# A change to a kernel

A Trainium2 kernel in raw Bass. Each change is traced through the code before it is run; then its result is given, and at the end why.

## The inputs

From the reference program:

~~~python
D_MODEL = 1024
BATCH = 1
SEQ = 256
DEPTH = 2
N_META = 16
BLOCK = 128
MLA_HEADS = 4
Q_LORA = 256
KV_LORA = 256
QK_NOPE = 128
QK_ROPE = 64
QK_HEAD = QK_NOPE + QK_ROPE
V_HEAD = 128
MLA_WIDTH = MLA_HEADS * V_HEAD
RET_HEADS = 4
RET_HEAD = 128
RET_WIDTH = RET_HEADS * RET_HEAD
MIX_WIDTH = MLA_WIDTH + RET_WIDTH
IN_SIZES = (Q_LORA, KV_LORA, QK_ROPE, RET_WIDTH, RET_WIDTH, RET_WIDTH, RET_WIDTH)
N_IN = sum(IN_SIZES)
D_FF = -(-(8 * D_MODEL) // (3 * 256)) * 256
ROPE_BASE = 10000.0
EPS = 1e-6
NEG_INF = -1e30
GRID_W = 64
CTX_LEN = 256
N_MIXERS = 3
N_POOL_LAYERS = len(range(0, DEPTH, N_MIXERS))
N_DIFF_LAYERS = len(range(1, DEPTH, N_MIXERS))
N_NAT_LAYERS = len(range(2, DEPTH, N_MIXERS))
D_FF_2 = ((8 * D_MODEL // 3 + 255) // 256) * 256
N_MOD = 9
POOL_WINDOWS = (2, 4, 8, 16)
POOL_GROUPS = len(POOL_WINDOWS)
POOL_GW = D_MODEL // POOL_GROUPS
DIFF_HEADS = 8
DIFF_HD = D_MODEL // DIFF_HEADS // 2
NAT_HEADS = 16
NAT_HD = D_MODEL // NAT_HEADS
def setup_inputs(seed=0):
    out = dict(first_inputs(seed))
    for name, value in second_inputs(seed + 1).items():
        if name != "x":
            out[name + "_2"] = value
    return out
def setup_inputs(seed=0):
    import zlib
    import numpy as np
    out = dict(_drawn_inputs(seed))
    spreads = {}
    factors = {'q_a_norm_g': 4.433,
     'q_norm_g': 4.878,
     'k_norm_g': 4.316,
     'mla_out_norm_g': 3.22,
     'ret_norm_g': 5.916,
     'ret_norm_b': 5.604,
     'ffn_norm_g': 3.307,
     'ada_b_2': 6.915,
     'pool_scale_2': 23.113,
     'diff_lam_2': 6.103,
     'diff_subln_g_2': 200.0,
     'ctx_2': 3.047,
     'norm_g_2': 4.728,
     'ffn_w_in_2': 2.729,
     'ffn_w_out_2': 2.731}
    for name, (base, spread) in spreads.items():
        noise = np.random.default_rng([zlib.crc32(name.encode()), seed]).standard_normal(out[name].shape)
        drawn = base * np.exp(spread * noise) if base else spread * noise
        out[name] = __import__('jax').numpy.asarray(drawn.astype(out[name].dtype))
    for name, factor in factors.items():
        out[name] = (out[name] * factor).astype(out[name].dtype)
    return out
~~~

## The kernel

This version passes the check below. Parts that the changes do not touch are left out, as marked.

~~~python
from contextlib import ExitStack
import numpy as np
import concourse.bass as bass
from concourse import mybir
F32 = mybir.dt.float32
F32R = mybir.dt.float32r
ALU = mybir.AluOpType
ACT = mybir.ActivationFunctionType
AX = mybir.AxisListType
P = 128
D = 1024
KT = D // P
# ... lines 13 to 17 left out
HEADS = 4
# ... lines 19 to 57 left out
C_ID, C_ONES, C_SEL0, C_SEL1, C_PM, C_PR, C_PD, C_MASK, C_CENTRE, C_CM = 0, 128, 896, 897, 256, 384, 512, 640, 768, 898
# ... lines 59 to 63 left out
NC_ = C_EPS + 2
M_NORM, M_LAT, M_Q, M_K, M_RET, M_MLA, NCOL = 0, 16, 22, 34, 46, 58, 70
def constant_tables():
# ... lines 67 to 80 left out
    t[:, C_MASK:C_MASK + P] = np.where(i[None, :] > i[:, None], np.float32(NEG), 0.0)
# ... lines 82 to 108 left out
def build(nc, dram, out):
    ctx = ExitStack()
    with ctx:
# ... lines 112 to 133 left out
        tab = sb("tab", [P, NC_])
# ... lines 135 to 152 left out
        with ExitStack() as mix1:
# ... lines 154 to 159 left out
            krp = sb("krp", [P, HEADS, T1], F32, mix1)
            qf = sb("qf", [P, 6, T1], F32, mix1)
# ... lines 162 to 168 left out
        kf = lat
# ... lines 170 to 178 left out
        mo = [qf[:, :, :].rearrange("p a n -> p (a n)")[:, 512 * q:512 * (q + 1)] for q in range(3)]
        mosq = [(krp if q == 0 else kf)[:, :, :].rearrange("p a n -> p (a n)")[:, 512 * (q % 2):512 * (q % 2) + 512] for q in range(3)]
# ... lines 181 to 194 left out
        gpt = ctx.enter_context(nc.psum_tensor("gpt", [P, 4, 512], F32))
# ... lines 196 to 198 left out
        mb = [mbt[:, i, :] for i in range(4)]
# ... lines 200 to 228 left out
        mla_s, mla_ss, mla_mean, mla_rcol, mla_f, mla_y, scale_ready = (sem(n) for n in (
            "mla_s", "mla_ss", "mla_mean", "mla_rcol", "mla_f", "mla_y", "scale_ready"))
# ... lines 231 to 253 left out
        ident = tab[:, C_ID:C_ID + P]
        ones = tab[:, C_ONES:C_ONES + P]
        sel = [tab[:, C_SEL0:C_SEL0 + 1], tab[:, C_SEL1:C_SEL1 + 1]]
        eps = tab[:, C_EPS:C_EPS + 1]
# ... lines 258 to 322 left out
        RO = [gflat[2], gflat[3]]
# ... lines 324 to 346 left out
        def rope1(k):
# ... lines 348 to 351 left out
            return qf[:, 4 + k - 9, :], C_PM, C_CM, C_SM
# ... lines 353 to 376 left out
        def _(sp):
# ... lines 378 to 384 left out
            sp.dma_start(tab[:, 0:C_CM], dram["tab"][:, 0:C_CM]).then_inc(tab_in, 16)
# ... lines 386 to 388 left out
            def rest(i):
                a = slice(REST[i], REST[i + 1])
                sp.dma_start(tab[:, a], dram["tab"][:, a]).then_inc(rest_in, 16)
# ... lines 392 to 458 left out
        def _(pool):
            nc.gpsimd.memset(mhalf[:, :], -0.5).then_inc(half_ready, 1)
            pool.wait_ge(half_ready, 1)
            def load_ada(f):
                for ph in range(4):
# ... lines 464 to 466 left out
                    def pair(i, count):
# ... lines 468 to 472 left out
                    with pool.Fori(0, PAIRS[ph] - 1) as i:
                        pair(i, n)
                    pair(PAIRS[ph] - 1, final)
# ... lines 476 to 483 left out
            def rope(r0, k, item, n, ra, ready):
# ... lines 485 to 488 left out
                nc.gpsimd.tensor_tensor(ra[:, k % 2, :], tile, tab[:, cc:cc + n], ALU.mult).then_inc(rot_c, 1)
# ... lines 490 to 503 left out
            for L in range(DEPTH):
# ... lines 505 to 528 left out
                if L == DEPTH - 1:
                    pool.wait_ge(cs_mean, 1)
                    c = slice(M_CTX, M_CTX + 2)
# ... lines 532 to 549 left out
            def o_power(g):
                pool.wait_ge(o_mean, g + 1)
                c = slice(M_O + 4 * g, M_O + 4 * g + 4)
# ... lines 553 to 562 left out
        def _(pe):
# ... lines 564 to 581 left out
            def norm_rows(ni):
                tt = token_tiles(NORMS[ni][1])
                pe.wait_ge(rcol_ready, chain(ni) + 1)
                for j, (t0, c0, size) in enumerate(tt):
                    last = mm(mb[1][:, t0 + c0:t0 + c0 + size], rcol[:, j:j + 1].to_broadcast([P, P]), ident[:, c0:c0 + size],
                              start=True, stop=True)
                last.then_inc(row_ready, 1)
            def keep_clock(n, bank, x=None):
                x = tab[:, 0:T1] if x is None else x
# ... lines 591 to 610 left out
            def context_rows():
                pe.wait_ge(cs_rcol, 1)
                for j in range(2):
                    last = mm(mb[3][:, j * P:(j + 1) * P], rcol[:, M_CTX + j:M_CTX + j + 1].to_broadcast([P, P]), ident,
# ... lines 615 to 632 left out
            def half_rows(ni, c):
                pe.wait_ge(hrcol_ready, half_chain(ni, c) + 1)
                for j in range(2):
                    last = mm(mb[1 + 2 * c][:, j * P:(j + 1) * P], rcol[:, 2 * c + j:2 * c + j + 1].to_broadcast([P, P]), ident,
                              start=True, stop=True)
                last.then_inc(hrow_ready, 1)
            def gemm_half(p, b, kt, banks, hi, lo, c, done, at=None, between=None):
# ... lines 640 to 642 left out
                a = slice(c * SEQ, (c + 1) * SEQ)
# ... lines 644 to 651 left out
            def gemm_part(b, hi, lo, c, ks, ready, r0, done=False):
                a = slice(c * SEQ, (c + 1) * SEQ)
# ... lines 654 to 741 left out
            def xn(ni, n):
                a = slice(XN_AT[ni], XN_AT[ni] + n)
                return (lambda k: xn_hi[:, k, a]), (lambda k: xn_lo[:, k, a])
            def mid(f, n):
                a = slice(MID_AT[f], MID_AT[f] + n)
# ... lines 747 to 785 left out
            def perm(r0, k, item, n, ready, bank):
# ... lines 787 to 790 left out
                mm(bank[:, 0:n], tab[:, cp:cp + P], tile, start=True, stop=True).then_inc(perm_ready, 1)
            def layer1(L):
# ... lines 793 to 800 left out
                def v_turn(r):
                    for j, (t0, tn_) in enumerate(MTOK if r else TOK):
                        for h in range(HEADS):
                            o, z = VT[j][0:tn_, h * P:(h + 1) * P], zv[:, h, t0:t0 + tn_]
                            if r:
                                last = nc.tensor.transpose(o, z, ident)
                            else:
                                last = mm(o, z, tab[:, C_CENTRE:C_CENTRE + P], start=True, stop=True)
# ... lines 809 to 827 left out
                def rows(bank, c, tt, step):
                    for j, (t0, c0, size) in enumerate(tt):
                        r = rcol[:, c + j * step:c + j * step + 1].to_broadcast([P, P])
                        last = mm(bank[:, t0 + c0:t0 + c0 + size], r, ident[:, c0:c0 + size], start=True, stop=True)
# ... lines 832 to 869 left out
                def r_pv(h):
# ... lines 871 to 873 left out
                    else:
                        pe.wait_ge(evac_done, done_at(base + S_RV + 1))
                    for j, (t0, tn_) in enumerate(TOK):
                        last = mm(RO[h % 2][:, t0:T1], v_ret[0:tn_, j, h * P:(h + 1) * P],
                                  ret_p[0:tn_, h % 2, RET_AT[j]:RET_AT[j] + T1 - t0], start=(j == 0), stop=(j == 2))
                    last.then_inc(rpv_done, 1)
                def gate(m, ks, thin=None):
                    tile_gemm(T_RG + m, 4 if m == 0 else 0, KT, hi, lo, ks, thin)
                def q_thin(k):
                    for i in range(2 * k, 2 * k + 2):
                        q, h = i // HEADS, i % HEADS
                        if q not in m_tiles(L):
                            continue
                        t0, tn_ = MTOK[q]
                        last = mm(mb[1][0:tn_, i:i + 1], qsq[:, h, t0:t0 + tn_], ones[:, 0:1], start=True, stop=True)
                        if i == 11:
                            last.then_inc(q_col, 1)
                def k_thin(k):
                    for i in range(2 * k, 2 * k + 2):
                        t0 = TT1[i // HEADS][0]
                        last = mm(mb[0][:, i:i + 1], ksq[:, i % HEADS, t0:t0 + P], ones[:, 0:1], start=True, stop=True)
                        if i == 11:
                            last.then_inc(k_col, 1)
                def r_thin(k):
                    for i in range(2 * k - 4, 2 * k - 2) if k >= 2 else ():
                        t0 = TT1[i // HEADS][0]
                        last = mm(RO[0][:, i:i + 1], sqb[:, i % HEADS, t0:t0 + P], ones[:, 0:1], start=True, stop=True)
                        if i == 11:
                            last.then_inc(ret_col, 1)
                first, second = range(0, KT // 2), range(KT // 2, KT)
                tile_gemm(T_KPE, 0, KT, hi, lo)
                pe.wait_ge(lat_t, L * 4 + 4)
                pe.wait_ge(late_scale, 4 * L + 4)
                v_turn(0)
                pe.wait_ge(lat_ready, L * 4 + LORA_T)
                for m in range(4):
                    q_gemm(T_Q + m, KT + m * LORA_T)
                r_scores(0)
                perm(L * ROPES1, 8, rope1(8), T1, lambda e: e.wait_ge(kpe_ready, 2 * L + 2), ROT2[0])
                for m in range(2):
                    q_gemm(T_Q + 4 + m, m * LORA_T)
                r_scores(1)
                pe.wait_ge(lat_ready, L * 4 + 4)
                kv_gemm(0, 4)
                r_pv(0)
                kv_gemm(1, 8)
                r_scores(2)
                r_pv(1)
                kv_gemm(2, 12)
                for k in (9, 10):
                    perm(L * ROPES1, k, rope1(k), T1, lambda e, k=k: e.wait_ge(qr_gain, L * 2 + k - 8), ROT2[k % 2])
                r_scores(3)
                kv_gemm(3, 0)
                r_pv(2)
                pe.wait_ge(rot_s, L * ROPES1 + 11)
                pe.wait_ge(qk_sq, L * 19 + 11)
                def qk_thin(k):
                    if k < 6:
                        q_thin(k)
                        return
                    pe.wait_ge(qk_sq, L * 19 + 19)
                    k_thin(k - 6)
                gate(0, first, qk_thin)
                r_pv(3)
                gate(0, second, qk_thin)
                gate(1, first, lambda k: k_thin(k + 2))
                wait_evac(pe, L, T_KV + 7)
                pe.wait_ge(rp_ready, L * HEADS + 4)
                pe.wait_ge(q_mean, L + 1)
                v_turn(1)
                gate(1, second)
                pe.wait_ge(k_rcol, L + 1)
                pe.wait_ge(v_ready, L * 6 + 6)
                for h in range(HEADS):
                    rows(mb[h], M_K + h, TT1, 4).then_inc(k_row, 1)
                pe.wait_ge(osq_ready, L * HEADS + 4)
                gate(2, range(KT), r_thin)
                def ret_rows(hs):
                    for h in hs:
                        rows(gflat[(h + 2) % 4], M_RET + h, TT1, 4).then_inc(ret_row, 1)
# ... lines 954 to 965 stand in the diff
                    pe.wait_ge(mla_exp, turn_of(L, q) + 1)
                    for j in range(q + 1):
                        t0, ks = MTOK[j]
                        for h in range(HEADS):
                            last = nc.tensor.transpose(mb[2 if q == 0 else j][0:ks, h * tn_:(h + 1) * tn_],
                                                       prob[q][0:tn_, h, t0:t0 + ks], ident[0:tn_, 0:tn_])
                    last.then_inc(mla_turn, 1)
                def m_pv(q):
                    tn_ = MTOK[q][1]
                    pe.wait_ge(mla_pt, turn_of(L, q) + 1)
                    for h in range(HEADS):
                        for j in range(q + 1):
                            ks = MTOK[j][1]
                            last = mm(MO[q][0:tn_, h * P:(h + 1) * P], turned[q][j][0:ks, h * tn_:(h + 1) * tn_],
                                      v_ret[0:ks, j, h * P:(h + 1) * P], start=(j == 0), stop=(j == q))
                    last.then_inc(mla_o, 1)
                def mo_turn(q):
                    tn_ = MTOK[q][1]
                    pe.wait_ge(mla_y, turn_of(L, q) + 1)
                    for h in range(HEADS):
                        last = nc.tensor.transpose(MO_T[q][h // 2][:, h * tn_:(h + 1) * tn_], mo[q][0:tn_, h * P:(h + 1) * P],
                                                   ident[0:tn_, 0:tn_])
                    last.then_inc(mla_ot, 1)
                pe.wait_ge(an_ready, L + 1)
                pe.wait_ge(rope_done, L * ROPES1 + 11)
                m_scores(2)
                gate(3, range(KT))
                pe.wait_ge(ret_rcol, L + 1)
                ret_rows((0, 1))
                wait_evac(pe, L, T_RG + 2)
                wait_evac(pe, L, T_RG + 3)
                ret_rows((2, 3))
                pe.wait_ge(ret_v, L * 4 + 2)
                if L == 0:
                    m_scores(0)
                m_scores(1)
                m_turn(2)
                c0, n = OUT_TOK[L]
                def hi(k):
                    at = (MO_AT if k < HEADS else Y_AT)[L] + c0
                    return (cn_hi if k < HEADS else xn_hi)[:, k, at:at + n]
                def lo(k):
                    at = (MO_AT if k < HEADS else Y_AT)[L] + c0
                    return (cn_lo if k < HEADS else xn_lo)[:, k, at:at + n]
                def out_part(b, ks):
                    s = 2 * (pl + S_OUT // 2) + b
                    pe.wait_ge(lo_ready, done_at(s))
                    pe.wait_ge(evac_done, free_at(s))
                    for k in ks:
                        if k >= HEADS and b == 0:
                            pe.wait_ge(y_ready, L * HEADS + k - HEADS + 1)
                        for m in range(2):
                            o = gp[b][m][:, 0:n]
                            j = m * KT + k
                            mm(o, w_hi[b][:, j, :], hi(k), start=(k == HEADS), stop=False)
                            mm(o, w_hi[b][:, j, :], lo(k), start=False, stop=False)
                            last = mm(o, w_lo[b][:, j, :], hi(k), start=False, stop=False)
                    return last
                def out_tokens(b, q):
                    first = MTOK[2][0] - c0
                    a = slice(0, n) if b == 1 else slice(first, n) if q == 2 else slice(0, first)
                    for k in range(HEADS):
                        if b == 0:
                            pe.wait_ge(mo_lo, HEADS * turn_of(L, q) + k + 1)
                        for m in range(2):
                            o = gp[b][m][:, a]
                            j = m * KT + k
                            mm(o, w_hi[b][:, j, :], hi(k)[:, a], start=False, stop=False)
                            mm(o, w_hi[b][:, j, :], lo(k)[:, a], start=False, stop=False)
                            last = mm(o, w_lo[b][:, j, :], hi(k)[:, a], start=False, stop=(q == 1 and k == HEADS - 1))
                    return last
                out_part(0, (4, 5))
                m_pv(2)
                if L == 0:
                    m_turn(0)
                m_turn(1)
                out_part(0, (6,))
                if L == 0:
                    m_pv(0)
                m_pv(1)
# ... lines 1046 to 1063 left out
            def mix_in(c, g):
# ... lines 1065 to 1070 left out
                for j in range(2):
                    o = gflat[g][:, j * SEQ:(j + 1) * SEQ]
                    a = slice(c * SEQ + j * P, c * SEQ + (j + 1) * P)
                    for k in range(2):
                        t = slice(4 * (g % 2) + 2 * k, 4 * (g % 2) + 2 * k + 2)
# ... lines 1076 to 1081 left out
            def mix_out(c, g):
                pe.wait_ge(z_ready, 4 * c + g + 1)
                for m in range(2):
                    for j in range(2):
                        t0 = j * (SEQ - BAND)
                        band = tab[:, C_BAND + (2 * g + j) * BAND:C_BAND + (2 * g + j + 1) * BAND]
# ... lines 1088 to 1157 left out
            def v_part(p, t):
# ... lines 1159 to 1163 left out
                a = slice(t * P, (t + 1) * P)
# ... lines 1165 to 1199 left out
            def d_scores(u):
# ... lines 1201 to 1204 left out
                for j in range(2):
                    a = slice(64 * j, 64 * j + 64)
                    last = mm(mb[j][:, :], dq[a, h, q * P:(q + 1) * P], dk[a, h, :], start=True, stop=True)
                last.then_inc(ms_ready, 1)
            def d_turn(u):
# ... lines 1210 to 1214 left out
                for j in range(4):
                    last = nc.tensor.transpose(mb[2][:, j * P:(j + 1) * P], dp[:, u % 2, 0, j * P:(j + 1) * P], ident)
# ... lines 1217 to 1227 left out
            def o_turned(g):
                pe.wait_ge(o_y, g + 1)
                for i in range(4):
                    last = nc.tensor.transpose(mb[2][:, i * P:(i + 1) * P], dy[:, i * P:(i + 1) * P], ident)
# ... lines 1232 to 1276 left out
        def _(act):
# ... lines 1278 to 1293 left out
            def mix_high(L, m):
                a = slice(XN_AT[2 * L], XN_AT[2 * L] + T1)
# ... lines 1296 to 1305 left out
            def norm2_half(ni, l, which, c, ks):
                for k in ks:
# ... lines 1308 to 1311 left out
                    a = slice(c * SEQ, (c + 1) * SEQ)
# ... lines 1313 to 1436 left out
            def layer1(L):
# ... lines 1438 to 1465 left out
                def kv_tiles(h):
                    tile(T_KV + 2 * h, kf[:, h, :])
                    tile(T_KV + 2 * h + 1, zv[:, h, :])
                def ret_out(h):
                    act.wait_ge(rpv_done, L * HEADS + h + 1)
                    A(zq[:, h, :], RO[h % 2][:, 0:T1], ACT.Copy).then_inc(ro_ready, 1)
# ... lines 1472 to 1492 left out
                for m in range(4):
                    tile(T_Q + m, qf[:, m, :])
                mix_split(2)
                for m in range(4, 6):
                    tile(T_Q + m, qf[:, m, :])
# ... lines 1498 to 1516 left out
                def m_exp(q):
                    t0, tn_ = MTOK[q]
                    end = t0 + tn_
                    act.wait_ge(mla_nm, 3 if L == 0 and q < 2 else turn_of(L, q) + 1)
                    for h in range(HEADS):
                        o, w = (RO[1], 288 + 16 * h) if q == 0 else (RO[h // 2], 144 * (h % 2)) if q == 1 else (mb[h], 0)
                        u = 4 * q + h
                        last = A(prob[q][0:tn_, h, 0:end], o[0:tn_, w:w + end], ACT.Exp, bias=sm[0:tn_, 1, u:u + 1],
# ... lines 1525 to 1746 left out
        def _(dve):
# ... lines 1748 to 1781 left out
            def half_columns(ni, c):
                h = half_chain(ni, c)
                cols = slice(2 * c, 2 * c + 2)
# ... lines 1785 to 1829 left out
            def scaled_half(ni, c, k):
                l, which = HALF_MOD[ni]
                t_sem, _, done, x0 = half_of(ni, c)
                a = slice(c * SEQ, (c + 1) * SEQ)
# ... lines 1834 to 1838 left out
            def lo_half(ni, c, k):
                l, which = HALF_MOD[ni]
                _, h_sem, done, x0 = half_of(ni, c)
                a = slice(c * SEQ, (c + 1) * SEQ)
# ... lines 1843 to 1853 left out
            def mix_low(L, m):
                dve.wait_ge(xh_ready, 2 * L * KT + m + 1)
                a = slice(XN_AT[2 * L], XN_AT[2 * L] + T1)
                V.scalar_tensor_tensor(xn_lo[:, m, a], R[:, m, 0:T1], col(vec1, L * NV1 + V_ATTN + m), xn_hi[:, m, a].bitcast(F32),
                                       ALU.mult, ALU.subtract).then_inc(xn_ready, 1)
            def scaled(ni, k, l, which, n, side):
                for c in range(n // SEQ):
                    a = slice(c * SEQ, (c + 1) * SEQ)
# ... lines 1862 to 1864 left out
            def norm2(ni, xi, l, which):
                n = NORMS[ni][1]
                dve.wait_ge(row_ready, whole(ni) + 1)
                def lo(k):
                    dve.wait_ge(xh_ready, xi * KT + k + 1)
                    for c in range(n // SEQ):
                        a = slice(XN_AT[ni] + c * SEQ, XN_AT[ni] + (c + 1) * SEQ)
# ... lines 1872 to 1892 left out
            def ffn(p0, f, n, residual, nxt, ni, gate=None, late=(), scaled_by=None):
# ... lines 1894 to 1904 left out
                for half, (up, cnt) in enumerate(((FF_A // 2, FF_A), (FF_B // 2, FF_B))):
# ... lines 1906 to 1921 left out
                    def hidden_lo(j, b):
                        dve.wait_ge(mid_h, j0 + j + 1)
                        a = slice(MID_AT[f], MID_AT[f] + n)
# ... lines 1925 to 2056 left out
            def late_low(ni, m):
                c0, n = NORMS[ni]
                dve.wait_ge(xh_ready, ni * KT + m + 1)
                a = slice(XN_AT[ni], XN_AT[ni] + n)
# ... lines 2061 to 2095 left out
            def rope(r0, k, item, n, ra, rb, bank):
                tile, _, _, cs = item
                dve.wait_ge(perm_ready, perms_to(r0 // ROPES1, k) + 1 if r0 < DEPTH * ROPES1 else perms_to(DEPTH, 8) + k + 1)
                V.tensor_tensor(rb[:, k % 2, :], bank[:, 0:n], tab[:, cs:cs + n], ALU.mult).then_inc(rot_s, 1)
# ... lines 2100 to 2102 left out
            def rope_swapped(L, k):
# ... lines 2104 to 2106 left out
                V.tensor_tensor(x, x, tab[:, cs:cs + T1], ALU.mult).then_inc(rot_s, 1)
# ... lines 2108 to 2110 left out
            def layer1(L):
# ... lines 2112 to 2150 left out
                def cn_low(i):
                    dve.wait_ge(lat_h, L * 4 + i + 1)
                    a = slice(CN_AT, CN_AT + T1)
# ... lines 2154 to 2169 left out
                def q_squares(n):
                    for m in (2 * n, 2 * n + 1):
                        wait_evac(dve, L, T_Q + m)
                        V.tensor_tensor(qsq[:, m, :], qf[:, m, :], qf[:, m, :], ALU.mult).then_inc(qk_sq, 1)
                def decay(h):
# ... lines 2175 to 2177 left out
                    for j, (t0, tn_) in enumerate(TOK):
                        a = slice(RET_AT[j], RET_AT[j] + T1 - t0)
                        last = V.tensor_tensor(ret_p[0:tn_, h % 2, a], RS[h % 2][0:tn_, a],
                                               tab[0:tn_, C_DEC + h * T1:C_DEC + h * T1 + T1 - t0], ALU.mult)
                    last.then_inc(rp_ready, 1)
                def k_squares(h):
# ... lines 2184 to 2186 left out
                    V.tensor_tensor(ksq[:, h, :], kf[:, h, :], kf[:, h, :], ALU.mult).then_inc(qk_sq, 1)
# ... lines 2188 to 2205 left out
                for h in range(HEADS):
                    a = slice(64 * (h % 2), 64 * (h % 2) + 64)
                    V.tensor_tensor(qsq[a, h, :], qsq[a, h, :], qsq[a, 4 + h // 2, :], ALU.add).then_inc(qk_sq, 1)
                for k in (4, 5):
                    V.tensor_scalar(qf[:, k, :], qf[:, k, :], col(lv, V_QR), None, ALU.mult).then_inc(qr_gain, 1)
# ... lines 2211 to 2232 left out
                for h in range(HEADS):
                    dve.wait_ge(k_row, L * 4 + h + 1)
                    V.scalar_tensor_tensor(kf[:, h, :], kf[:, h, :], gqk[:, 0:1], mb[h][:, 0:T1], ALU.mult, ALU.mult)
                    last = V.scalar_tensor_tensor(krp[:, h, :], kpe[:, :], sel[h % 2], mb[h][:, 0:T1], ALU.mult, ALU.mult)
                last.then_inc(an_ready, 1)
                dve.wait_ge(ret_col, L + 1)
                V.scalar_tensor_tensor(mcol[:, M_RET:M_RET + 12].rearrange("p (t h) -> p t h", h=HEADS),
                                       RO[0][:, 0:12].rearrange("p (t h) -> p t h", h=HEADS), 1.0 / P,
# ... lines 2241 to 2243 left out
                def scores_of(q):
                    if q == 0:
                        return RO[1][0:16, 288:352].rearrange("p (h n) -> p h n", n=16)
# ... lines 2247 to 2249 left out
                def m_max(q):
                    tn_ = MTOK[q][1]
                    c = slice(4 * q, 4 * q + 4)
                    dve.wait_ge(mla_s, 3 if L == 0 and q < 2 else turn_of(L, q) + 1)
# ... lines 2254 to 2260 left out
                def m_inverse(q):
                    tn_ = MTOK[q][1]
                    c = slice(4 * q, 4 * q + 4)
# ... lines 2264 to 2269 left out
                def m_mean(q):
                    tn_ = MTOK[q][1]
                    c = slice(4 * q, 4 * q + 4)
# ... lines 2273 to 2282 left out
                def m_y(q):
                    tn_ = MTOK[q][1]
                    c = slice(4 * q, 4 * q + 4)
# ... lines 2286 to 2293 left out
                def m_lo(q):
                    t0, tn_ = MTOK[q]
                    a = slice(MO_AT[L] + t0, MO_AT[L] + t0 + tn_)
# ... lines 2297 to 2315 left out
                for h in range(HEADS):
                    dve.wait_ge(y_h, L * HEADS + h + 1)
                    a = slice(Y_AT[L], Y_AT[L] + T1)
# ... lines 2319 to 2384 left out
            def derive(l, w):
                n = l * 3 + w
                dve.wait_ge(ada_used, 2 + (n + 1) * 3 * KT)
                o = slice(n * KT, (n + 1) * KT)
                g = vec2[:, W_NORM + n * KT:W_NORM + (n + 1) * KT].unsqueeze(2).to_broadcast([P, KT, 2])
                s = slice((3 * n + 1) * KT, (3 * n + 2) * KT)
                t = slice((3 * n + 2) * KT, (3 * n + 3) * KT)
# ... lines 2392 to 2487 left out
            def o_stats(g):
                a = slice(4 * g, 4 * g + 4)
# ... lines 2490 to 2589 left out
def lay_out(a):
# ... lines 2591 to 2653 left out
    d["tab"] = constant_tables()
# ... lines 2655 to 2665 left out
~~~

## The check

Each version is built for the chip and then run in the instruction-level simulator with its race detector on. The run must end, and the outputs must be finite and agree with the reference within bounds. A version can fail by a data race, a semaphore race, a deadlock, NaN or inf, wrong values, a read of memory that it has not written, or a refusal by the build. The simulator fills memory that was never written with NaN and refuses most reads of bytes that still belong to an earlier tile.

## Change 1, to the kernel above

~~~diff
--- before.py
+++ after.py
@@ -954,12 +954,17 @@
                 def m_scores(q):
                     t0, tn_ = MTOK[q]
                     end = t0 + tn_
-                    for h in range(HEADS):
-                        o, w = (RO[1], 288 + 16 * h) if q == 0 else (RO[h // 2], 144 * (h % 2)) if q == 1 else (mb[h], 0)
-                        a = o[0:tn_, w:w + end]
-                        mm(a, qf[:, h, t0:end], kf[:, h, 0:end], start=True, stop=False)
-                        mm(a, qf[:, 4 + h // 2, t0:end], krp[:, h, 0:end], start=False, stop=False)
-                        last = mm(o[0:tn_, w + t0:w + end], ident[:, 0:tn_], tab[:, C_MASK:C_MASK + tn_], start=False, stop=True)
+                    def place(h):
+                        return (RO[1], 288 + 16 * h) if q == 0 else (RO[h // 2], 144 * (h % 2)) if q == 1 else (mb[h], 0)
+                    for pair in ((0,), (1,), (2,), (3,)) if q == 0 else ((0, 3), (1, 2)):
+                        for h in pair:
+                            o, w = place(h)
+                            mm(o[0:tn_, w:w + end], qf[:, h, t0:end], kf[:, h, 0:end], start=True, stop=False)
+                            mm(o[0:tn_, w + t0:w + end], ident[:, 0:tn_], tab[:, C_MASK:C_MASK + tn_], start=False, stop=False)
+                        for h in pair:
+                            o, w = place(h)
+                            r = slice(64 * (h % 2), 64 * (h % 2) + 64)
+                            last = mm(o[0:tn_, w:w + end], qf[r, 4 + h // 2, t0:end], krp[r, h, 0:end], start=False, stop=True)
                     last.then_inc(mla_s, 1)
                 def m_turn(q):
                     tn_ = MTOK[q][1]
~~~

### Trace

1. The diff has one hunk, inside `m_scores(q)` on the PE queue.
   - A helper `place(h)` returns the (bank, column) pair that the old loop computed inline.
   - The head loop becomes a loop over pairs: `((0,), (1,), (2,), (3,))` for q = 0, else `((0, 3), (1, 2))`.
   - Per pair, the no-rope product (`start=True`) and the mask product come first. The mask now has `stop=False`.
   - The rope product comes last, on 64 partitions `r` instead of 128, with `stop=True`.
   - It touches PSUM banks `RO[0]`, `RO[1]` and `mb[0..3]`, the SBUF tensors `qf`, `kf`, `krp`, `tab`, and the semaphore `mla_s`.

2. Placement by hand. The mask width `tab[:, C_MASK:C_MASK + tn_]` and the name `288 + 16 * h` give tn_ = 16 for q = 0. The stride of 144 for q = 1 fits end = 144.
   - q = 0: all heads are in `RO[1]`, columns 288, 304, 320, 336, which matches `RO[1][0:16, 288:352]` in `scores_of`.
   - q = 1: heads 0 and 1 are in `RO[0]` at 0 and 144; heads 2 and 3 are in `RO[1]` at 0 and 144. These end at column 288, where q = 0 begins.
   - q = 2: head h is in `mb[h]` at 0.

   `place` returns the same expression as the removed line, so every reader finds its scores where it did before.

3. Does 64 rows give the same rope product as 128? The old product contracted all rows of `qf[:, 4 + h // 2, ...]` with `krp[:, h, ...]`. `krp` is written by `V.scalar_tensor_tensor(krp[:, h, :], kpe[:, :], sel[h % 2], mb[h][:, 0:T1], ALU.mult, ALU.mult)`, so it is scaled per partition by `sel[h % 2]`.
   - Which half belongs to head h shows in the q statistics: `a = slice(64 * (h % 2), 64 * (h % 2) + 64)` followed by `qsq[a, h, :] + qsq[a, 4 + h // 2, :]`. Rope tile 4 holds heads 0 and 1, tile 5 heads 2 and 3, even heads on partitions 0–63 and odd heads on 64–127.
   - The new `r` is that same slice: h = 0 gives 0:64 of tile 4, h = 1 gives 64:128 of tile 4, h = 2 gives 0:64 of tile 5, h = 3 gives 64:128 of tile 5.
   - The table lines filling `C_SEL0` and `C_SEL1` are left out. A full-row product over a tile holding two heads is right only if the selector keeps that head's half and zeros the other. The passing version therefore added only zero terms on the rows now skipped.

4. Does accumulation survive the reordering? The Trainium skill's PSUM page says a first matmul clears the written bits of the whole 2 KiB bank on the quadrants it writes, and that a second open group in one bank loses its sum.
   - q = 1, first pair: head 0 opens in `RO[0]`, head 3 opens in `RO[1]`. They are different banks, so head 3's `start=True` does not clear head 0's bits. Then rope 0 adds in `RO[0]` and rope 3 adds in `RO[1]`.
   - q = 1, second pair: head 1's `start=True` clears `RO[0]`, where head 0 has already had its last product. Its data stays. Head 2 does the same to head 3 in `RO[1]`.
   - A pairing (0, 1) would have shared `RO[0]`; the code pairs (0, 3) and (1, 2), one head from each bank.
   - q = 2: four banks, no sharing.
   - q = 0: single-head tuples, so each group ends before the next opens in `RO[1]`.

   Bits clear where an earlier group sits, but no later product adds there.

5. Mask before rope. The mask product writes `w + t0:w + end`, a subset of `w:w + end` that the no-rope product has just marked as written, so it adds. The rope product then adds over all of `w:w + end` and carries `stop=True`, over the full range of the group. In masked entries the sum is NEG plus a finite score in either order; elsewhere the mask adds 0. The change is rounding only, and `ident` and the mask columns are the same operands as before.

6. Row tiles and bank collisions. Even heads' rope products run on rows 0–63 and odd heads' on 64–127, so two adjacent ones may run together. Two writes from different row tiles into one bank at once are a collision.
   - q = 1: rope 0 (rows 0–63, `RO[0]`) beside rope 3 (rows 64–127, `RO[1]`): different banks. Rope 1 (rows 64–127, `RO[0]`) beside rope 2 (rows 0–63, `RO[1]`): different banks.
   - q = 2: `mb[0]` beside `mb[3]`, `mb[1]` beside `mb[2]`.
   - In one bank, are rope 0 and rope 1 of q = 1 ever adjacent? Between them stand head 1's 128-row no-rope and mask products and head 2's. A 128-row product uses the rows of both tiles.
   - q = 0, all in `RO[1]`: rope 0 (0–63), no-rope 1 (128 rows), mask 1 (128 rows), rope 1 (64–127). Full-array products separate every two half-height ones; this is why q = 0 does not pair.
   - From `m_scores(0)` to `m_scores(1)`: rope 3 in `RO[1]` is followed by full products of head 0 in `RO[0]` and of head 3 in `RO[1]` before rope 0 and rope 3.

   No half-height product meets the other half in its own bank without a full product between.

7. Legality of the new operands. Both start at partition 64·(h % 2), 64 tall, which is a row-tile boundary; the output starts at partition 0. Stationary is `qf[r, 4 + h // 2, t0:end]`, at most 128 columns; moving is `krp[r, h, 0:end]`, at most 272 columns, inside a bank. `d_scores` issues the same form, `dq[a, h, ...]` with `a = slice(64 * j, 64 * j + 64)` into `mb[j]`, through the same `mm`. The body of `mm` is left out.

8. Producers and waits. `pe.wait_ge(an_ready, L + 1)` follows the last `krp` write over all heads, and the earlier `kf` and `krp` writes are on the same DVE queue; the PSUM page says its queue is strict FIFO. The reads of `mb[h]` by those instructions precede it too, so head 3 being written second in `mb[3]` is no earlier than that read. `rope_done` at `L * ROPES1 + 11` covers `qf` rope tiles. For `RO[0]` and `RO[1]`, `pe.wait_ge(ret_v, L * 4 + 2)` stands ahead of `m_scores(0)` and `m_scores(1)` and covers the rows of `ret_rows((0, 1))`, which went to `gflat[2]` and `gflat[3]`. No wait was between the heads, so the new head order steps over none.

9. The increment. `last` was head 3's mask; it is now head 2's rope for q = 1, 2 and head 3's rope for q = 0. For q = 1, 2 head 1's rope issued earlier may run beside it, but the TensorE page says matmuls, concurrent row tiles included, complete in program order, so one increment on the last covers all. Counts for L = 0: q = 2 gives 1, q = 0 gives 2, q = 1 gives 3, matching `3 if L == 0 and q < 2`. One increment per call remains.

10. Weighing. No count, address or producer moved; the dropped rows are zeros. The riskiest new access is the half-height rope product run beside its neighbour, with a group open in each of two banks. The pairing `((0, 3), (1, 2))` closes it, together with the singles for q = 0. The remaining doubt is the unseen selector columns and `mm`. The forecast is a pass.

Verdict before the run: it passes the check (chance of passing: 90 in 100).

### Result

The version failed with a data race.

~~~text
PsumBankConflict: PSUM bank conflict (core 0): PE WRITE(gpt) and the earlier PE WRITE(gpt) both use PSUM bank 3, partitions 0-31, and nothing orders them: the earlier instruction is PE instruction #747 and engine PE is only synchronized with PE instructions through #738. PSUM collision: two Tensor Engine matmuls from different row tiles (stationary operands at SBUF partitions 0 and 64, tiling mode 64x32) write the same PSUM bank quadrant (partitions 0-15 and 0-15) without ordering. The PE array runs different row tiles of one tiling mode concurrently; on trn2 this is NRT error 1004 (PSUM_COLLISION) at 4 or more fp32 columns per matmul and silently wrong sums at 1-2 columns.
Prior Instruction I-2632 :  PE Matmult out=[dt.float32@gpt_set+1824:[[2048, 16], [1, 16]]] in=[dt.float32@krp_set:[[1088, 64], [1, 16]], dt.float32@qf_set+1088:[[1632, 64], [1, 16]]] start_tensor_calc=False stop_tensor_calc=True tile_size=(64, 32) tile_position=(0, 0) 
Current Instruction I-2635 :  PE Matmult out=[dt.float32@gpt_set+1840:[[2048, 16], [1, 16]]] in=[dt.float32@krp_set+69904:[[1088, 64], [1, 16]], dt.float32@qf_set+105536:[[1632, 64], [1, 16]]] start_tensor_calc=False stop_tensor_calc=True tile_size=(64, 32) tile_position=(64, 0) 
~~~

## Trying a fix

The message names head 0's and head 1's rope products of `m_scores(0)`: 1824 = 3·512 + 288 and 1840 = 3·512 + 304, both in `RO[1]`. Operand offsets 105536 = 64·1632 + 1088 and 69904 = 64·1088 + 272 put I-2635 on partition 64, tile 4. The `r = slice(...)` line set this off. Step 6 trusted the two full-height products between; to this checker they are queue order only, and PE is synchronized only through #738, before #747. For q = 1 the same slip puts heads 0 and 1 in `RO[0]`, heads 2 and 3 in `RO[1]`. A repair must give each shared bank at most one half-height row tile. Moving heads would need left-out reader lines, so ropes of q = 0 and q = 1's second pair contract all rows; the others stay half-height.

~~~diff
--- before.py
+++ after.py
@@ -964,5 +964,5 @@
                         for h in pair:
                             o, w = place(h)
-                            r = slice(64 * (h % 2), 64 * (h % 2) + 64)
+                            r = slice(64 * (h % 2), 64 * (h % 2) + 64) if q == 2 or q == 1 and pair == (0, 3) else slice(0, P)
                             last = mm(o[0:tn_, w:w + end], qf[r, 4 + h // 2, t0:end], krp[r, h, 0:end], start=False, stop=True)
                     last.then_inc(mla_s, 1)
~~~

For q = 1 only head 0 is half-height in `RO[0]` and only head 3 in `RO[1]`; q = 2 keeps one head per bank; q = 0 has none. No bank then meets both row tiles within these calls. Full-row ropes add the zero rows that the passing version added. Half beside full in one bank drew no report at I-2633 or I-2634. Waits and counts stay. The remaining risk is a left-out user of these banks on another row tile. Chance of passing: 88 in 100.

The patched version passed the check.

The run confirms that no reported row-tile pair remains; the patched version was not run on a chip. The patch cures the fault, but half height is given up for q = 0 and for heads 1 and 2 of q = 1. The q = 1 part was not tested alone. "A repair must give each shared bank at most one half-height row tile" is too strong: a completion wait between the tiles would also do. The "zero rows" rest on left-out selector lines.

## Why change 1 failed

The rule that decides is in the message and on the Trainium skill's PSUM page: different row tiles must not write one bank at the same time, and software must synchronize them. Before the change each rope product contracted all 128 rows, so no two heads sharing a bank used different row tiles.

On a chip, the page gives error 1004 for writes that overlap at 4 or more columns; here there are 16. Whether the two 128-row products in between prevent the overlap was not run.

The trace in hindsight. Step 6 listed the exact pair and closed it with "Full-array products separate every two half-height ones". That was assumed: the PSUM page puts the synchronization on software, and the printed hunk has no wait between heads. Four heads in `RO[1]` with an alternating `r` were enough to show the hazard.

The same step passed q = 1, where heads sharing a bank use opposite halves. That is the same exposure; the failing run stopped before it, and the patched version mends it too.

Step 9 holds: matmuls complete in program order, which supports the single increment. That order does not keep two writes apart in a bank, since the PSUM page still reports collisions between row tiles. Step 10 repeated the error of step 6 by resting on the pairing and on "the singles for q = 0". Step 4 also misstates the page: when a second group opens in a bank, it is the first group that loses its partial sum. Its conclusion about the bits stands.

To carry over. When matmuls are split into row tiles, check that no two from different row tiles of one tiling mode write the same PSUM bank and quadrant without a synchronization; full-height matmuls issued between them are not such a synchronization for this checker.
